# Hybrid layer: three attention variants, gated recurrences, short convolution, feed-forward block

A Trainium2 kernel in raw Bass, and a series of changes to it. Each change is traced through the code, then its result is given.

The kernel records instructions into five `Queue` objects, one per engine, and each engine's block replays its queue in order. A call returns a token, a semaphore and a count, and `wait` adds a semaphore wait only where the queue has not yet recorded one as large. `first_normed` scales columns of `X` on VectorE and splits them into `hh` on ScalarE and `hl` on GpSimd; its tokens go into `htok`, which the later projections wait on. PSUM banks and work tiles come from `Ring` objects whose buffers' `free` lists carry the tokens of the last users. Generators such as the attention units, `rg_steps` and `hgrn_steps` are advanced between the matmuls of projections, so their instructions interleave with the main line when the queues are built.

## The inputs

The reference program's inputs, by name, type and shape:

~~~text
x: float32 [1, 512, 1024]
norm_gain: float32 [1, 1024]
w_in: float32 [1, 1024, 8456]
b_forget: float32 [1, 8]
lambda_q1: float32 [1, 64]
lambda_k1: float32 [1, 64]
lambda_q2: float32 [1, 64]
lambda_k2: float32 [1, 64]
subln_gain: float32 [1, 128]
sinks: float32 [1, 8]
w_up_a: float32 [1, 512, 1024]
w_up_b: float32 [1, 512, 1024]
w_up_c: float32 [1, 512, 1024]
w_o: float32 [1, 1024, 1024]
final_gain: float32 [1024]
p_2: float32 [1, 1, 512, 256]
norm_mix_gain_2: float32 [1, 1024]
w_in_2: float32 [1, 1024, 3072]
rg_conv_w_2: float32 [1, 4, 384]
rg_conv_b_2: float32 [1, 384]
rg_w_r_2: float32 [1, 6, 64, 64]
rg_b_r_2: float32 [1, 6, 64]
rg_w_i_2: float32 [1, 6, 64, 64]
rg_b_i_2: float32 [1, 6, 64]
rg_lambda_2: float32 [1, 384]
hg_lower_bounds_2: float32 [1, 384]
sc_conv_w_2: float32 [1, 3, 256]
mix_out_gain_2: float32 [1, 1024]
w_out_2: float32 [1, 1024, 1024]
norm_ffn_gain_2: float32 [1, 1024]
ffn_w_up_2: float32 [1, 1024, 5632]
ffn_conv_w_2: float32 [1, 3, 5632]
ffn_w_down_2: float32 [1, 2816, 1024]
ple_w_proj_2: float32 [1, 256, 1024]
ple_w_gate_2: float32 [1, 1024, 1024]
final_norm_gain_2: float32 [1024]
~~~

## The kernel

This version passes the check below. Parts that the changes do not touch are left out, as marked.

~~~python
import math
from contextlib import ExitStack
import numpy as np
import concourse.bass as bass
from concourse import mybir
F32 = mybir.dt.float32
F32R = mybir.dt.float32r
U8 = mybir.dt.uint8
ALU = mybir.AluOpType
ACT = mybir.ActivationFunctionType
AXX = mybir.AxisListType.X
P = 128
T = 512
KD = 8
BLK = 4
NEG = -1.0e30
LOWEST = -3.0e38
LEVELS = [4, 8, 16, 32]
MASKS = len(LEVELS) * 128 + 512
MIDDLE = 21.84
DEEP = 3
WK = [3, 4, 5, 0, 1, 2, 6, 7]
NPAIR = 22
QA, KA, VA, GA, QB, KB, VB, GB, QC, KC, VC, FC, GC, GM = (
    0, 512, 1024, 1536, 2048, 2560, 2688, 2816, 3328, 3840, 4352, 4864, 4872, 5384)
AU, AG, BQ, BF, BV, BG, CB, CC, CV = 0, 384, 768, 1152, 1536, 1920, 2304, 2560, 2816
VEC = {}
# ... lines 28 to 36 left out
NVEC = _vec_table()
def plan_units():
    units = []
    def fm(name, col, width=P, nk=KD):
        units.append([(name, k, col, width) for k in range(nk)])
    def tm(name, col, nb):
        for k in range(KD):
            units.append([(name, k, col + P * e, P) for e in range(nb)])
# ... lines 45 to 101 left out
class Queue:
    def __init__(self, sem):
        self.sem, self.n, self.items, self.seen = sem, 0, [], {}
    def wait(self, toks):
        for tok in toks:
            if isinstance(tok, list):
                self.wait(tok)
            elif tok is not None and self.seen.get(tok[0].name, 0) < tok[1]:
                self.seen[tok[0].name] = tok[1]
                self.items.append(tok)
    def __call__(self, fn, toks=(), inc=True):
        self.wait(toks)
        self.n += inc
        self.items.append((fn, inc))
        return (self.sem, self.n)
    @property
    def last(self):
        return (self.sem, self.n)
# ... lines 120 to 130 left out
    def __init__(self, ap):
        self.ap, self.free = ap, []
class Ring:
    def __init__(self, aps):
        self.bufs, self.i = [Buf(a[:, :]) for a in aps], 0
    def next(self):
        b = self.bufs[self.i % len(self.bufs)]
        self.i += 1
        return b
def build(nc, wall, xT, pT, vec, cst, cu8, rgw, out):
    units = plan_units()
    with ExitStack() as ctx:
        base = 16512
        place = {}
        def at(name, shape, dt, off):
            return nc.alloc_sbuf_tensor_at(name, shape, dt, offset=off)
        class Area:
            def __init__(self, start):
                self.p = start
            def __call__(self, name, cols, dt=F32, size=4):
                t = at(name, [P, cols], dt, self.p)
                place[name] = self.p
                self.p += (cols * size + 63) // 64 * 64
                assert self.p <= 229368, (name, self.p)
                return t
        NR, NS = 5, 6
        LOOK = 5
# ... lines 158 to 161 left out
        CST = ar("cst", 128 * 4 + 512 + 256 + 512)
        CU8 = ar("cu8", MASKS, U8, 1)
        VECS = ar("vecs", NVEC)
        SM = ar("sm", 96)
        HH = ar("HH", KD * T, F32R)
        HL = ar("HL", KD * T, F32R)
# ... lines 168 to 172 left out
        DA = CST[:, 512:1024]
        DB = CST[:, 1024:1280]
        m64 = CST[:, 1280:1792]
        def lvmask(l):
            return CU8[:, 128 * l:128 * l + 128]
        b4mask = CU8[:, 128 * len(LEVELS):MASKS]
        def v(name, i=0, n=1):
            o = VEC[name][0] + i
            return VECS[:, o:o + n]
        pb = [ctx.enter_context(nc.psum_tensor(f"pb{i}", [P, T], F32)) for i in range(8)]
        def sem(name):
            return ctx.enter_context(nc.semaphore(name))
        PE, AC, DV, PO, SP = (Queue(sem(n)) for n in ("s_pe", "s_ac", "s_dv", "s_po", "s_sp"))
        def act(o, i, f=ACT.Copy, w=(), bias=None, scale=1.0, accum=None):
            kw = {}
            if bias is not None:
                kw["bias"] = bias
            if accum is not None:
                kw["accum_out"] = accum
            return AC(lambda e: e.activation(o, i, f, scale=scale, **kw), w)
        def tables(name):
            AC(lambda e: e.preload_act_table_set(name), inc=False)
        LNEXP, EXPTANH = "natural_log_exp_and_others", "exp_and_others"
        def tt(o, a, b, op, w=(), q=None):
            return (q or DV)(lambda e: e.tensor_tensor(o, a, b, op), w)
        def ts(o, a, s1, s2=None, op0=ALU.mult, op1=None, w=(), q=None):
            if op1 is None:
                return (q or DV)(lambda e: e.tensor_scalar(o, a, s1, None, op0), w)
            return (q or DV)(lambda e: e.tensor_scalar(o, a, s1, s2, op0, op1), w)
        def stt(o, a, s, b, op0, op1, w=()):
            return DV(lambda e: e.scalar_tensor_tensor(out=o, in0=a, scalar=s, in1=b, op0=op0, op1=op1), w)
        def addmax(o, a, b, mx, w=()):
            return DV(lambda e: e.tensor_tensor_reduce(o, a, b, 1.0, LOWEST, ALU.add, ALU.max, mx), w)
        def recip(o, a, w=()):
            return DV(lambda e: e.reciprocal(o, a), w)
        def vcopy(o, a, w=(), q=None):
            return (q or DV)(lambda e: e.tensor_copy(o, a), w)
        def scan(o, d0, d1, w=()):
            return DV(lambda e: e.tensor_tensor_scan(o, d0, d1, 0.0, ALU.mult, ALU.add), w)
        def mm(o, l, r, start=True, stop=True, w=(), inc=False, skip=False):
            return PE(lambda e: e.matmul(o, l, r, start=start, stop=stop, skip_group_check=skip), w, inc)
        def tp(o, i, w=(), inc=False):
            return PE(lambda e: e.transpose(o, i, ident), w, inc)
        dma_n = {}
        def dma(q, o, i, s, w=()):
            q.wait(w)
            q.items.append((lambda e: e.dma_start(o, i), s))
            dma_n[s.name] = dma_n.get(s.name, 0) + 16
            return (s, dma_n[s.name])
        def split(src, hi, lo, w, q=None):
            a = act(hi, src, w=w)
            b = tt(lo, src, hi.bitcast(F32), ALU.subtract, [a, *w], q or PO)
            return [a, b]
        def gain_split(src, gain, hi, lo, w):
            a = act(hi, src, w=w, scale=gain)
            b = stt(lo, src, gain, hi.bitcast(F32), ALU.mult, ALU.subtract, [a, *w])
            return [a, b]
# ... lines 230 to 232 left out
            def __init__(self):
                self.loaded, self.done, self.parts = {}, {}, {}
                self.u, self.b, self.next_split = -1, 0, 0
            def load(self, u):
                if u < len(units):
                    n = int(offs[u + 1] - offs[u])
                    self.loaded[u] = dma(SP, raw[u % NR][:, 0:n], wall[:, int(offs[u]):int(offs[u + 1])],
                                         s_raw[u % NR], [self.parts.get(u - NR)])
# ... lines 241 to 289 left out
        X = at("X", [P, KD * T], F32, arena)
        def xk(k):
            return X[:, T * k:T * k + T]
# ... lines 293 to 309 left out
        S = Ring([b[:, :] for b in pb[4:7]])
        TB = S
        YB = Ring([pb[7][:, :]])
# ... lines 313 to 318 left out
        kC = [a1(f"kC{t}", T) for t in range(4)]
        vC = [a1(f"vC{m}", T) for m in range(4)]
        qB = [a1(f"qB{t}", T) for t in range(4)]
        kB = a1("kB", T)
# ... lines 323 to 334 left out
        CQ = a1("CQ", 32)
# ... lines 336 to 338 left out
        MH = at("MH", [P, KD * T], F32R, work0)
        ML = at("ML", [P, KD * T], F32R, work0 + 4 * KD * T)
# ... lines 341 to 343 left out
        MF = at("maskf", [P, MASKS], F32, place["gms4"])
        rst, rst8, rcol = qB[3][:, :], qB[2][:, :], SM[:, 56:60]
        acc, *sqs = (at(f"sq0{i}", [P, T], F32, place[f"exB{i}"])[:, :] for i in range(3))
        sqb = Ring(sqs)
# ... lines 348 to 370 left out
        def norm_columns():
            bank = TB.next()
            for m in range(4):
                tm_ = mm(bank.ap[:, m:m + 1], rst[0:1, P * m:P * m + P], ones[0:1, 0:1], w=[trst, bank.free],
                         inc=m == 3)
            tc = vcopy(rcol, bank.ap[:, 0:4], [tm_])
            bank.free = [tc]
            return tc
        tmp = Ring([b.ap for b in sqb.bufs])
        def first_normed(ks):
            for k in ks:
                b = tmp.next()
                t1 = stt(b.ap, xk(k), v("norm_gain", k), rst, ALU.mult, ALU.mult, [trst, tacc, b.free])
                sp = split(b.ap, hh[k], hl[k], [t1])
                b.free = sp
                htok.append(sp)
            return [AC.last, DV.last, PO.last]
        background = []
        def step(n=1):
            for _ in range(n):
                while background:
                    try:
                        next(background[0])
                        break
                    except StopIteration:
                        background.pop(0)
        def drain_background():
            while background:
                step()
# ... lines 400 to 417 left out
            def pre(self):
                pass
            def late(self):
                pass
# ... lines 422 to 454 left out
        class UnitC(Unit):
            neg = {}
            def __init__(self, h, i):
                self.h, self.i, self.t, self.r = h, i, h // 2, 64 * (h % 2)
                self.width = P * (i + 1)
# ... lines 460 to 483 left out
            def normal(self):
                st = self.st.ap
                t = recip(st[:, 3:4], st[:, 2:3], [self.te])
                self.tp = ts(self.p.ap[:, 0:self.width], self.p.ap[:, 0:self.width], st[:, 3:4], w=[t])
                self.st.free = [self.tp]
            def values(self):
# ... lines 490 to 497 left out
                t = finish_values(us, [y.ap[u.r:u.r + 64, P * i:P * i + P] for u in us],
                                  [lambda j, u=u: vC[j][:, 64 * u.h:64 * u.h + 64] for u in us], tok["vC"], y.free)
                if i == 3:
                    tok["yC", self.t] = vcopy(qC[self.t][:, :], y.ap, [t, tok["scoreC", self.t]])
                    y.free = [tok["yC", self.t]]
        class UnitA(Unit):
            def __init__(self, h, i):
                self.h, self.i = h, i
                self.width = P * (i + 1)
            def pre(self):
                if self.i == 0:
                    UnitA.nb = Br.next()
                    UnitA.tn = ts(UnitA.nb.ap, DA, 2.0 ** (-2 * (self.h + 1)), w=[UnitA.nb.free])
                self.nb, self.tn = UnitA.nb, UnitA.tn
# ... lines 512 to 559 left out
                    tok["yA", h] = stt(dst, dst, subg, sq.ap, ALU.mult, ALU.mult, [t2, tok["subg"]])
                    sq.free = [tok["yA", h]]
        class UnitB(Unit):
            def __init__(self, t, s, i):
                self.t, self.r, self.i, self.h = t, 64 * s, i, t + 4 * s
                UnitB.nb = {}
                self.j0 = max(i - 1, 0)
                self.width = P * (i + 1 - self.j0)
            def pre(self):
                if self.i == 0:
                    nb = Br.next()
                    UnitB.nb[self.r] = nb, ts(nb.ap[:, 0:256], DB, 2.0 ** -(self.h + 1), w=[nb.free])
                self.nb, self.tn = UnitB.nb[self.r]
            def scores(self):
                i, r = self.i, self.r
                self.st = Sr.next()
                bank = S.next()
                t = mm(bank.ap[:, 0:self.width], qB[self.t][r:r + 64, P * i:P * i + P],
                       kB[r:r + 64, P * self.j0:P * i + P], w=[tok["qB"], tok["kB"], bank.free], inc=True)
                tok["scoreB", self.t] = t
                self.p, self.te, tm_ = self.softmax(bank, t, self.nb.ap[:, 256 - self.width:256], self.tn,
                                                    self.width, 0, v("sinks", self.h))
                self.nb.free = [self.addt]
                st = self.st.ap
                self.te2 = act(st[:, 4:5], v("sinks", self.h), ACT.Exp, [tm_], bias=st[:, 1:2])
            def normal(self):
                st, wd = self.st.ap, self.width
                t = tt(st[:, 5:6], st[:, 2:3], st[:, 4:5], ALU.add, [self.te, self.te2])
                t = recip(st[:, 3:4], st[:, 5:6], [t])
                self.tp = ts(self.p.ap[:, 0:wd], self.p.ap[:, 0:wd], st[:, 3:4], w=[t])
                self.st.free = [self.tp]
            def values(self):
                if self.r == 0:
                    UnitB.pair = self
                    return
                i = self.i
                if i == 0:
                    UnitB.y = YB.next()
                y = UnitB.y
                us = [UnitB.pair, self]
                t = finish_values(us, [y.ap[u.r:u.r + 64, P * i:P * i + P] for u in us],
                                  [lambda j, u=u: vB[:, P * (u.j0 + j) + u.r:P * (u.j0 + j) + u.r + 64] for u in us],
                                  tok["vB"], y.free)
                if i == 3:
                    tok["yB", self.t] = vcopy(qB[self.t][:, :], y.ap, [t, tok["scoreB", self.t]])
                    y.free = [tok["yB", self.t]]
        def slot(i):
            if i in (2, 5, 7):
                step()
        lam, subg = SM[:, 8:9], SM[:, 9:10]
        lam_init = 0.8 - 0.6 * math.exp(-0.3 * 0)
        lv = VEC["lam_vec"][0]
        scr = THr.bufs[0].ap
        tl = []
        for j in range(2):
            tl.append(DV(lambda e, j=j: e.tensor_tensor_reduce(
                scr[:, 64 * j:64 * j + 64], VECS[:, lv + 128 * j:lv + 128 * j + 64],
                VECS[:, lv + 128 * j + 64:lv + 128 * j + 128], 1.0, 0.0, ALU.mult, ALU.add,
                SM[:, 10 + j:11 + j]), [tvec]))
        t = act(SM[:, 12:14], SM[:, 10:12], ACT.Exp, tl)
        t = tt(SM[:, 14:15], SM[:, 12:13], SM[:, 13:14], ALU.subtract, [t])
        tok["lam"] = ts(lam, SM[:, 14:15], lam_init, op0=ALU.add, w=[t])
        tok["subg"] = ts(subg, v("subln"), 1.0 - lam_init, w=[tvec])
        def fm_tile(col, dst, scale=None, on=None, w=()):
            b = main.next()
            t = proj(b.ap, "win", col, hh, hl, htok, b.free, between=slot)
            if on is DV:
                t = vcopy(dst, b.ap, [t, *w]) if scale is None else ts(dst, b.ap, scale, w=[t, *w])
            else:
                t = act(dst, b.ap, w=[t, *w], scale=scale or 1.0)
            b.free = [t]
            return t
        def first_tile(col, ring=None, between=None):
            b = (ring or main).next()
            return b, proj(b.ap, "win", col, mh, ml, ptok, b.free, between=between)
        bk = [main.next() for _ in range(4)]
        tkc = [None] * 4
        for k in range(KD):
            hi, lo, parts, end = ws.take(("win", k, KC), 4)
            for m in range(4):
                h_, l_ = hi[:, P * m:P * m + P], lo[:, P * m:P * m + P]
                mm(bk[m].ap, h_, mh[k], start=k == 0, stop=False, w=[bk[m].free, parts[0], ptok[k][0]])
                mm(bk[m].ap, h_, ml[k], start=False, stop=False, w=[ptok[k]])
                tkc[m] = mm(bk[m].ap, l_, mh[k], start=False, stop=k == KD - 1, w=[parts[1]], inc=True)
            ws.done[ws.u] = tkc[3]
        trst, trst8 = first_norm()
        for m in range(4):
            tok["kC"] = tt(kC[m][:, :], bk[m].ap, rst, ALU.mult, [tkc[m], trst8])
            bk[m].free = [tok["kC"]]
        def query_tile(t, ring=None, between=None):
            b, tk = first_tile(QC + P * t, ring, between)
            return lambda: queries(t, b, tk)
        def queries(t, b, tk):
            tok["qC"] = tt(qC[t][:, :], b.ap, rst8, ALU.mult, [tk, trst8])
            b.free = [tok["qC"]]
        scratch = nc.dram_tensor("c_sums", (8, T), F32, kind="Internal").ap()
        def forget_sums():
            b = S.next()
            for m in range(4):
                t = mm(b.ap[0:8, P * m:P * m + P], CQ[:, 8 * m:8 * m + 8], ident, w=[tfc, b.free], inc=m == 3)
            fx, fn, fa = (GMs[i][0:8, :] for i in range(3))
            t1 = tt(fx, b.ap[0:8, :], rst[0:8, :], ALU.mult, w=[t, trst])
            b.free = [t1]
            t1 = ts(fx, fx, VECS[0:8, VEC["b_forget"][0]:VEC["b_forget"][0] + 1], op0=ALU.add, w=[t1, tvec])
            t2 = ts(fn, fx, 0.0, op0=ALU.min, w=[t1])
            t3 = stt(fa, fn, -2.0, fx, ALU.mult, ALU.add, [t2])
            t4 = act(fa, fa, ACT.Exp, [t3], scale=-1.0)
            t4 = act(fa, fa, ACT.Ln, [t4, teps], bias=one[0:8, :])
            t5 = tt(fn, fn, fa, ALU.subtract, [t4])
            tok["c"] = scan(cT[0:8, :], ones[0:8, 0:1].to_broadcast([8, T]), fn, [t5])
            t5 = ts(fx, cT[0:8, :], -1.0, w=[tok["c"]])
            tok["cw"] = dma(SP, scratch, fx, s_cw, [t5])
        t0 = query_tile(0, S)
        trc = norm_columns()
        t0()
        query_tile(1, S)()
        bs = [main.next() for _ in range(4)]
        bf = [YB.next(), *(S.next() for _ in range(3))]
        tm4 = [None] * 4
        for k in range(KD):
            hi, lo, parts, end = ws.take(("win", k, VC), 5)
            for m in range(4):
                xs = slice(P * m, P * m + P)
                for x, w_, i in ((mh, hi, 0), (mh, lo, 1), (ml, hi, 2)):
                    for b, c in ((bs[m], slice(0, 256)), (bf[m], slice(256, 520))):
                        tm4[m] = mm(b.ap[:, 0:c.stop - c.start], x[k][:, xs], w_[:, c], start=k == 0 and i == 0,
                                    stop=k == KD - 1 and i == 2, w=[b.free, parts, ptok[k]] if i == 0 else (),
                                    inc=i == 2 and b is bf[m])
            ws.done[ws.u] = tm4[3]
            first_free = first_normed([k])
        tfc = [vcopy(CQ[:, 8 * m:8 * m + 8], bf[m].ap[:, 256:264], [tm4[m]]) for m in range(4)]
        for b, c in ((bs, slice(0, 256)), (bf, slice(256, 512))):
            for m in range(4):
                tok["vC"] = act(vC[m][:, c], b[m].ap[:, 0:256], w=[tm4[m], trc, tfc[m]], scale=rcol[:, m:m + 1])
                b[m].free = [tok["vC"], tfc[m]]
        query_tile(2, None, lambda k: forget_sums() if k == 5 else None)()
        b, tm4 = first_tile(QC + P * 3)
        queries(3, b, tm4)
        bank = TB.next()
        for m in range(4):
            tk = mm(bank.ap[:, 8 * m:8 * m + 8], cT[0:8, P * m:P * m + P], ident[0:8, 0:8],
                    w=[tok["c"], bank.free], inc=m == 3)
        tok["cq"] = vcopy(CQ[:, :], bank.ap[:, 0:32], [tk])
        bank.free = [tok["cq"]]
        work_free = [tm4]
        for r in (Pr, PTr, Br, Nr, Wr):
            for b in r.bufs:
                b.free = [work_free]
        background.append(pipeline([UnitC(2 * t + s, i) for t in range(4) for i in range(4) for s in range(2)]))
        xfree = [first_free, tok["qC"]]
        tcu8 = dma(SP, MF[:, :], cu8, s_c[2])
        for t in range(4):
            tok["kA"] = fm_tile(KA + P * t, kA[t][:, :], w=xfree)
        for t in range(4):
            tok["qA"] = fm_tile(QA + P * t, qA[t][:, :], 0.125, w=xfree)
        bs = [main.next() for _ in range(4)]
        tm4 = proj_tokens(bs, "win", VA, 4, hh, hl, htok, lambda k: step(1 + k % 2))
        for m in range(4):
            tok["vA"] = act(vA[m][:, :], bs[m].ap, w=[tm4[m]])
            bs[m].free = [tok["vA"]]
        background.append(pipeline([UnitA(h, i) for h in range(4) for i in range(4)]))
        tok["kB"] = fm_tile(KB, kB[:, :])
        vt = THr.next()
        t = fm_tile(VB, vt.ap, w=[tl])
        tvt = t
        for t in range(4):
            tok["qB"] = fm_tile(QB + P * t, qB[t][:, :], 0.125, w=xfree)
            if t == 0:
                bank = TB.next()
                for m in range(4):
                    t2 = tp(bank.ap[:, P * m:P * m + P], vt.ap[:, P * m:P * m + P], [tvt, bank.free], inc=m == 3)
                vt.free = [t2]
                tok["vB"] = act(vB[:, :], bank.ap, w=[t2])
                bank.free = [tok["vB"]]
        background.append(pipeline([UnitB(t, s, i) for t in range(4) for i in range(4) for s in range(2)]))
        def gate_tile(col, y, ty, hi, lo):
            b = main.next()
            t = proj(b.ap, "win", col, hh, hl, htok, b.free, between=slot)
            th = THr.next()
            t1 = act(th.ap, b.ap, ACT.Tanh, [t, th.free], scale=0.5)
            t1 = stt(th.ap, th.ap, 1.0, b.ap, ALU.add, ALU.mult, [t1])
            b.free = [t1]
            t1 = stt(th.ap, th.ap, 0.5, y, ALU.mult, ALU.mult, [t1, ty()])
            sp = split(th.ap, hi, lo, [t1])
            th.free = sp
            return sp
        def alias(name, like):
            return at(name, [P, T], F32R, place[like])
        ygh, ygl = {}, {}
        for t in range(4):
            ygh["c", t], ygl["c", t] = alias(f"ychi{t}", f"kC{t}"), alias(f"yclo{t}", f"qC{t}")
            ygh["a", t], ygl["a", t] = alias(f"yahi{t}", f"kA{t}"), alias(f"yalo{t}", f"qA{t}")
            ygh["b", t], ygl["b", t] = exB[t], alias(f"yblo{t}", f"qB{t}")
        ygt = {}
        def need(key):
            while key not in tok:
                step()
            return tok[key]
        for t in range(4):
            need(("yC", t))
            ygt["c", t] = gate_tile(GC + P * t, qC[t][:, :], lambda t=t: tok["yC", t], ygh["c", t][:, :],
                                    ygl["c", t][:, :])
        gmt = {}
        def gm_tile(d, j, buf, free=()):
            b = main.next()
            t = proj(b.ap, "win", GM + 1024 * j + P * d, hh, hl, htok, b.free, between=slot)
            gmt[d, j] = (act(buf, b.ap, ACT.Tanh, [t, *free], scale=0.5), buf)
            b.free = [gmt[d, j][0]]
        tcu8 = vcopy(CU8[:, :], MF[:, :], [tcu8], PO)
        for d in range(3):
            for j in range(3):
                gm_tile(d, j, GMs[3 * d + j][:, :], [tcu8])
        for t in range(4):
            need(("yA", t))
            ygt["a", t] = gate_tile(GA + P * t, qA[t][:, :], lambda t=t: tok["yA", t], ygh["a", t][:, :],
                                    ygl["a", t][:, :])
        for t in range(4):
            need(("yB", t))
            ygt["b", t] = gate_tile(GB + P * t, qB[t][:, :], lambda t=t: tok["yB", t], ygh["b", t][:, :],
                                    ygl["b", t][:, :])
        drain_background()
        att_free = [AC.last, DV.last, PE.last, PO.last]
        tsp = {}
        def rg_const():
            sl, nn = SM[:, 24:27], SM[:, 27:30]
            la = v("rg_lam", 0, 3)
            t = ts(nn, la, 0.0, op0=ALU.min, w=[tvec])
            t1 = stt(sl, nn, -2.0, la, ALU.mult, ALU.add, [t])
            t1 = act(sl, sl, ACT.Exp, [t1], scale=-1.0)
            t1 = act(sl, sl, ACT.Ln, [t1], bias=one)
            t1 = tt(sl, sl, nn, ALU.subtract, [t1])
            t1 = ts(SM[:, 30:33], sl, 8.0, w=[t1])
            tsp["sp8"] = [t1, ts(SM[:, 51:54], SM[:, 30:33], -1.0, w=[t1])]
# ... lines 793 to 804 left out
        for d in range(8):
# ... lines 806 to 814 left out
            for n, j in (("c", 2), ("a", 0), ("b", 1)):
# ... lines 816 to 821 left out
                b.free = [t]
                if prev is not None:
                    t2 = tt(gb, gb, prev[0], ALU.add, [t, prev[1]])
                    prev[2].free = [t2]
# ... lines 826 to 839 left out
        def c3(x, t):
            return x[:, T * t:T * t + T]
# ... lines 842 to 846 left out
        QH = [a2(f"QH{i}", 3 * T // 2) for i in range(2)]
        hv, gs = (a2(n, 3 * T) for n in ("hv", "gs"))
        ST = [a2(f"ST{p}", 2 * T) for p in range(3)]
        sch = [a2(f"sch{t}", T, F32R) for t in range(2)]
        scl = [a2(f"scl{t}", T, F32R) for t in range(2)]
        ZP = [a2(f"zp{i}", T + 16) for i in range(2)]
        offr = Ring([a2(f"off{i}", T) for i in range(2)] + [c3(g64, i) for i in range(2)])
        RGW = at("RGW", [P, 6 * P], F32, place["cst"] + 512 * 4)
# ... lines 855 to 898 left out
        def advance(gens):
            while gens:
                try:
                    next(gens[0])
                    return
                except StopIteration:
                    gens.pop(0)
        def tick(i=1):
            if i % 2:
                ticks[0] += 1
                if ticks[0] % 2:
                    advance(gates_bg)
                advance(heads_bg)
        def tile2(col, between=tick, ring=None):
            b = (ring or m3).next()
            return b, proj(b.ap, "win2", col, hh, hl, htok, b.free, between=between)
# ... lines 915 to 990 left out
        def blocks(x, h):
            return x[:, :].rearrange("p (b two r) -> p b two r", two=2, r=h)
        def hgrn_steps():
# ... lines 994 to 996 left out
            def factors(h, src):
                i = nth[0] % 2
                nth[0] += 1
                E, qh = Es[i], QH[i]
                g, d = blocks(src, h), blocks(E, h)
                nb = 3 * T // (2 * h)
                mid = g[:, :, 0, h - 1:h].to_broadcast([P, nb, h])
                w = [tG, efree[i], fence]
                t1 = tt(d[:, :, 0, :], mid, g[:, :, 0, :], ALU.subtract, w)
                t2 = tt(d[:, :, 1, :], g[:, :, 1, :], mid, ALU.subtract, w)
                t = act(E[:, :], E[:, :], ACT.Exp, [t1, t2])
                k_ = blocks(k3, h)
                tk_ = tt(d[:, :, 0, :], d[:, :, 0, :], k_[:, :, 0, :], ALU.mult, [t], PO if nth[0] > 2 else DV)
                qv = qh[:, :].rearrange("p (b r) -> p b r", r=h)
                tq_ = tt(qv, blocks(q3, h)[:, :, 1, :], d[:, :, 1, :], ALU.mult, [t, tq, efree[i], fence])
                return h, i, [tk_, tq_]
            def base():
                i = nth[0] % 2
                nth[0] += 1
                E = Es[i]
                g = g64[:, :].rearrange("p (b r) -> p b r", r=4)
                d = E[:, :].rearrange("p (b r) -> p b r", r=4)
                mid = g[:, :, 1:2].to_broadcast([P, 3 * P, 4])
                t = tt(d, g, mid, ALU.subtract, [tG, efree[i]])
                t1 = act(g64[:, :], E[:, :], ACT.Exp, [t, tmid], bias=up_mid)
                t2 = act(E[:, :], E[:, :], ACT.Exp, [t, t1, tmid], bias=down_mid, scale=-1.0)
                tq_ = tt(g64[:, :], g64[:, :], q3[:, :], ALU.mult, [t1, tq])
                tk_ = tt(E[:, :], E[:, :], k3[:, :], ALU.mult, [t2], PO)
                return 0, i, [tk_, tq_]
# ... lines 1026 to 1042 left out
            def scores_near(part):
                h, i, tf = part
                l = LEVELS.index(h)
                E, qv = Es[i], QH[i]
                for hd in range(6):
                    p, r = hd // 2, 64 * (hd % 2)
                    bank = x5.next()
                    for m in range(4):
                        for u in range(2):
                            x0 = T * p + P * m + 64 * u
                            t = mm(bank.ap[64 * u:64 * u + 64, 32 * m:32 * m + 32], E[r:r + 64, x0:x0 + 64],
                                   qv[r:r + 64, x0 // 2:x0 // 2 + 32], w=[tf, bank.free], inc=m == 3)
                    for u in range(2):
                        rows = slice(64 * u, 64 * u + 64)
                        dst = ST[p][rows, T * (hd % 2):T * (hd % 2) + T].rearrange(
                            "p (m u b two r) -> p m u b two r", u=2, m=4, two=2, r=h)[:, :, u, :, 1, :]
                        msk = lvmask(l)[rows, :].rearrange("p (m b r) -> p m b r", m=4, r=h)
                        src = bank.ap[rows, 0:128].rearrange("p (m b r) -> p m b r", m=4, r=h)
                        tc = DV(lambda e, dst=dst, msk=msk, src=src: e.copy_predicated(dst, msk, src),
                                [t, merged[p], tcu8])
                    merged[p] = [tc]
                    bank.free = [tc]
                    if hd % 2:
                        yield
                efree[i] = [t]
            def scores_base(part):
                _, i, tf = part
                E = Es[i]
                for hd in range(6):
                    p, r = hd // 2, 64 * (hd % 2)
                    bank = x5.next()
                    for m in range(4):
                        x0 = T * p + P * m
                        t = mm(bank.ap[:, P * m:P * m + P], E[r:r + 64, x0:x0 + P], g64[r:r + 64, x0:x0 + P],
                               w=[tf, bank.free], inc=m == 3)
                    dst = ST[p][:, T * (hd % 2):T * (hd % 2) + T]
                    tc = DV(lambda e, dst=dst, src=bank.ap: e.copy_predicated(dst, b4mask, src),
                            [t, merged[p], tcu8])
                    merged[p] = [tc]
                    bank.free = [tc]
                    yield
                efree[i] = [t]
            def near_values():
                for p in range(3):
                    for m in range(4):
                        for r in (0, 64):
                            hd = 2 * p + r // 64
                            t = mm(ob[p].ap[r:r + 64, P * m:P * m + P],
                                   hv[:, 384 * m + 64 * hd:384 * m + 64 * hd + 64],
                                   ST[p][:, T * (hd % 2) + P * m:T * (hd % 2) + P * m + P], start=m == 0,
                                   stop=False, w=[merged[p], thv, ob[p].free], inc=m == 3, skip=True)
                    yield
            def far(part, last):
                h, i, tf = part
                E, qv = Es[i], QH[i]
                pairs = [(0, 0, 2, 2), (1, 0, 2, 2)] if h == 256 else [(0, 0, 1, 1), (2, 1, 3, 1)]
                late = []
                for hd in range(6):
                    p, r = hd // 2, 64 * (hd % 2)
                    x0 = T * p
                    bank = x4.next()
                    off = 0
                    for s, c0, t0, n in pairs:
                        t = mm(bank.ap[:, off:off + P * n], E[r:r + 64, x0 + P * s:x0 + P * s + P],
                               qv[r:r + 64, x0 // 2 + P * c0:x0 // 2 + P * (c0 + n)], w=[tf, bank.free],
                               inc=True)
                        off += P * n
                    sc = offr.next()
                    tc = act(sc.ap[:, 0:off], bank.ap[:, 0:off], w=[t, sc.free, fence])
                    bank.free = [tc]
                    late.append((hd, sc, tc))
                    if len(late) > 2:
                        far_values(p - 1, late[0:2], pairs, last)
                        late = late[2:]
                    yield
                efree[i] = [t]
                far_values(2, late, pairs, last)
                yield
            def far_values(p, both, pairs, last):
                off = 0
                for s, c0, t0, n in pairs:
                    for hd, sc, tc in both:
                        r = 64 * (hd % 2)
                        t = mm(ob[p].ap[r:r + 64, P * t0:P * (t0 + n)], hv[:, 384 * s + 64 * hd:384 * s + 64 * hd + 64],
                               sc.ap[:, off:off + P * n], start=False, stop=last, w=[both[0][2], both[1][2], thv],
                               inc=True, skip=True)
                    off += P * n
                for hd, sc, tc in both:
                    sc.free = [t]
                if last:
                    tok["ho", p] = t
            parts = [factors(64, g512)]
            yield
            parts.append(factors(32, g64))
            yield
            for h in (16, 8, 4, 0):
                yield from (scores_64 if h == 16 else scores_near)(parts.pop(0))
                parts.append(factors(h, g64) if h else base())
                yield
                if not h:
                    yield
            yield from scores_near(parts.pop(0))
            parts.append(factors(128, g512))
            yield
            yield
            yield from scores_base(parts.pop(0))
            parts.append(factors(256, g512))
            yield
            for b, o in zip(offr.bufs[2:], range(2)):
                b.free = efree
            yield
            yield
            yield from near_values()
            yield
            yield from far(parts.pop(0), False)
            yield from far(parts.pop(0), True)
        heads_bg.append(hgrn_steps())
        bs = [x5.next() for _ in range(4)]
        tm4 = proj_tokens(bs, "win2", BV, 3, hh, hl, htok,
                          lambda k: advance(heads_bg) if k in (0, 1, 3, 6) else None)
        for m in range(4):
            t = act(hv[:, 384 * m:384 * m + 384], bs[m].ap[:, 0:384], w=[tm4[m], trc2, fence],
                    scale=rcol2[:, m:m + 1])
            bs[m].free = [t]
            thv.append(t)
        tu = []
        for t in range(3):
            b, tk_ = tile2(AU + P * t, tick if t else None)
            z = zr.next()
            tz = tt(z.ap[:, 16:16 + T], b.ap, r3, ALU.mult, w=[tk_, z.free])
            b.free = [tz]
            u = c3(U3, t)
            cw = VEC["rg_cw"][0] + 4 * t
            tt_ = ts(u, z.ap[:, 16:16 + T], VECS[:, cw + 3:cw + 4], v("rg_cb", t), ALU.mult, ALU.add, [tz, fence])
            for j in range(3):
                tt_ = stt(u, z.ap[:, 13 + j:13 + j + T], VECS[:, cw + j:cw + j + 1], u, ALU.mult, ALU.add, [tt_])
            z.free = [tt_]
            tu.append(tt_)
        def rg_steps():
            tr_, ti_ = [], []
            for t in range(3):
                for g, dst, lst in ((0, A3, tr_), (1, B3, ti_)):
                    b = x5.next()
                    tm_ = mm(b.ap, RGW[:, P * (2 * t + g):P * (2 * t + g) + P], c3(U3, t),
                             w=[tu[t], trw, b.free], inc=True)
                    ta = act(c3(dst, t), b.ap, ACT.Tanh, [tm_, tsp["hb"], fence],
                             bias=SM[:, 33 + 3 * g + t:34 + 3 * g + t], scale=0.5)
                    b.free = [ta]
                    lst.append(ts(c3(dst, t), c3(dst, t), 0.5, 0.5, ALU.mult, ALU.add, [ta]))
                yield
            for t in range(3):
                a, bb, u, g = c3(A3, t), c3(B3, t), c3(U3, t), c3(G3, t)
                t1 = act(g, a, ACT.Tanh, [tr_[t], tsp["sp8"], fence], scale=SM[:, 30 + t:31 + t])
                t2 = act(a, a, ACT.Exp, [t1], scale=SM[:, 51 + t:52 + t])
                t3 = tt(bb, bb, u, ALU.mult, [ti_[t]])
                t4 = act(u, a, ACT.Square, [t2, t3])
                t4 = stt(g, u, 1.0, g, ALU.add, ALU.mult, [t4, t1])
                tr_[t], ti_[t] = [t2], [t3, t4]
                yield
            t = act(G3[:, :], G3[:, :], ACT.Sqrt, [ti_[0], ti_[1], ti_[2]])
            tables(EXPTANH)
            for i in range(3):
                t1 = tt(c3(B3, i), c3(B3, i), c3(G3, i), ALU.mult, [t])
                tok["rg", i] = scan(c3(U3, i), c3(A3, i), c3(B3, i), [t1, tr_[i]])
                yield
        gates_bg.append(rg_steps())
        YMH, YML = {}, {}
        ytok = {}
        txb = []
        def residual():
            k = len(txb)
            t = act(xk(k), xk(k), w=[htok[k], ty[k]], scale=fg(k))
            txb.append(tt(xk(k), xk(k), r1, ALU.mult, [t, tr1], PO))
        scy = [at(f"scy{t}", [P, T], F32, place[f"scl{t}"])[:, :] for t in range(2)]
        scc = [at(f"scc{t}", [P, T], F32, place[f"sch{t}"])[:, :] for t in range(2)]
        cc, cz = [], []
        for t in range(2):
            b, tk_ = tile2(CC + P * t)
            t1 = tt(scc[t], b.ap, r6, ALU.mult, [tk_, tr6, fence])
            b.free = [t1]
            cc.append(t1)
            residual()
        for t in range(2):
            b, tk_ = tile2(CV + P * t)
            z = zr.next()
            t1 = tt(z.ap[:, 16:16 + T], b.ap, scc[t], ALU.mult, [tk_, cc[t], z.free])
            b.free = [t1]
            y = scy[t]
            cw = VEC["sc_cw"][0] + 3 * t
            t1 = ts(y, z.ap[:, 16:16 + T], VECS[:, cw + 2:cw + 3], w=[t1, fence])
            for j in range(2):
                t1 = stt(y, z.ap[:, 14 + j:14 + j + T], VECS[:, cw + j:cw + j + 1], y, ALU.mult, ALU.add, [t1])
            z.free = [t1]
            cz.append(tt(y, y, r3, ALU.mult, [t1], PO))
            residual()
        while gates_bg:
            tick()
        tgs = []
        for t in range(3):
# ... lines 1242 to 1275 left out
        def head_norms(items):
            for i in range(len(items) + 1):
# ... lines 1278 to 1284 left out
                if i:
                    k_, src_, dst_, sq_, t_, tf_, gate_ = last
                    t1 = stt(dst_, src_, v("mix_gain", k_), sq_, ALU.mult, ALU.mult, [tf_, t_, hfree])
                    if gate_ is not None:
                        t1 = tt(dst_, dst_, gate_, ALU.mult, [t1, tgs])
                    ytok[k_] = split(dst_, mixh[k_], mixl[k_], [t1, hfree, t_], DV if k_ in (3, 4, 5) else PO)
# ... lines 1291 to 1310 left out
        def later(gen):
            yield
            yield from gen
        heads_bg.append(later(head_norms(sc_items)))
        win2_free = [PE.last]
        def wout(b, d, ks, first, last, between=None):
            return proj(b.ap, "wout", P * d, mixh, mixl, ytok, b.free, ks, first=first, last=last, between=between)
        wb = [m3.next() for _ in range(3)]
        for ks in (WK[:3], WK[3:6]):
            while not all(k in ytok for k in ks):
                tick()
            for d in range(3):
# ... lines 1323 to 1366 left out
        FH = [a3(f"fh{j}", T, F32R) for j in range(NPAIR)]
        FL = [a3(f"fl{j}", T, F32R) for j in range(NPAIR)]
# ... lines 1369 to 1407 left out
        PR = at("PR", [P, 2 * T], F32, ffn_work)
        PH = at("PH", [P, 2 * T], F32R, ffn_work + 8 * T)
        PL = at("PL", [P, 2 * T], F32R, ffn_work + 16 * T)
# ... lines 1411 to 1434 left out
        PPA = a4("PP", KD * T)
        PP = [PPA[:, T * d:T * d + T] for d in range(8)]
# ... lines 1437 to 1474 left out
        H = T // 2
# ... lines 1476 to 1485 left out
        def half_embed(half, d, b, t):
            c = cs[half]
            t1 = tx67[half, d] = embed(b, d, t, c)
            tsq[half, d] = act(sq67[d - 6][:, c], xk(d)[:, c], ACT.Square, [t1, sq67_free[d - 6]])
# ... lines 1490 to 1522 left out
        def _(eng):
            SP.replay(eng)
        @block.scalar
        def _(eng):
            AC.replay(eng)
        @block.vector
        def _(eng):
            DV.replay(eng)
        @block.gpsimd
        def _(eng):
            PO.replay(eng)
        @block.tensor
        def _(eng):
            PE.replay(eng)
def constants():
# ... lines 1538 to 1551 left out
    for h in LEVELS:
        t = np.arange(64).reshape(-1, 2, h)[:, 1, :].ravel()[None, :]
        m = (s % 64 // (2 * h) == t // (2 * h)) & (s % (2 * h) < h)
        u8.append(np.tile(m, (1, 4)))
    t = np.arange(P)[None, :]
    u8.append(np.tile((s // 4 == t // 4) & (s <= t), (1, 4)))
    return np.ascontiguousarray(cst), np.ascontiguousarray(np.concatenate(u8, 1).astype(np.float32))
def kernel(**inputs):
# ... lines 1560 to 1573 left out
    def cols(a):
        return a.reshape(-1, P).T
    def rep(a):
        return _np.tile(a.reshape(1, -1), (P, 1))
    bf = _np.tile(g["b_forget"][0], P // 8).reshape(P, 1)
# ... lines 1579 to 1598 left out
    for n, a in arrays.items():
        arrays[n] = _np.ascontiguousarray(a)
        aps.append(nc.dram_tensor(f"in_{n}", a.shape, _mybir.dt.from_np(a.dtype), kind="ExternalInput").ap())
    out = nc.dram_tensor("outT", (1024, T), _mybir.dt.float32, kind="ExternalOutput").ap()
# ... lines 1603 to 1606 left out
~~~

## The check

Each version is built for the chip and then run in the instruction-level simulator with its race detector on. The run must end, and the outputs must be finite and agree with the reference within bounds. A version can fail by a data race (a PSUM bank conflict among them), a semaphore race, a deadlock, NaN or inf, wrong values, a read of memory that it has not written, or a refusal by the build. The simulator fills memory that was never written with NaN and refuses most reads of bytes that still belong to an earlier tile.

## Change 1, to the kernel above

~~~diff
--- before.py
+++ after.py
@@ -652,6 +652,7 @@
         def queries(t, b, tk):
             tok["qC"] = tt(qC[t][:, :], b.ap, rst8, ALU.mult, [tk, trst8])
             b.free = [tok["qC"]]
+            return first_normed((2 * t, 2 * t + 1))
         scratch = nc.dram_tensor("c_sums", (8, T), F32, kind="Internal").ap()
         def forget_sums():
             b = S.next()
@@ -686,15 +687,14 @@
                                     stop=k == KD - 1 and i == 2, w=[b.free, parts, ptok[k]] if i == 0 else (),
                                     inc=i == 2 and b is bf[m])
             ws.done[ws.u] = tm4[3]
-            first_free = first_normed([k])
         tfc = [vcopy(CQ[:, 8 * m:8 * m + 8], bf[m].ap[:, 256:264], [tm4[m]]) for m in range(4)]
         for b, c in ((bs, slice(0, 256)), (bf, slice(256, 512))):
             for m in range(4):
-                tok["vC"] = act(vC[m][:, c], b[m].ap[:, 0:256], w=[tm4[m], trc, tfc[m]], scale=rcol[:, m:m + 1])
+                tok["vC"] = act(vC[m][:, c], b[m].ap[:, 0:256], w=[tm4[m], trc], scale=rcol[:, m:m + 1])
                 b[m].free = [tok["vC"], tfc[m]]
         query_tile(2, None, lambda k: forget_sums() if k == 5 else None)()
         b, tm4 = first_tile(QC + P * 3)
-        queries(3, b, tm4)
+        first_free = queries(3, b, tm4)
         bank = TB.next()
         for m in range(4):
             tk = mm(bank.ap[:, 8 * m:8 * m + 8], cT[0:8, P * m:P * m + P], ident[0:8, 0:8],
@@ -1139,11 +1139,8 @@
                 yield from (scores_64 if h == 16 else scores_near)(parts.pop(0))
                 parts.append(factors(h, g64) if h else base())
                 yield
-                if not h:
-                    yield
             yield from scores_near(parts.pop(0))
             parts.append(factors(128, g512))
-            yield
             yield
             yield from scores_base(parts.pop(0))
             parts.append(factors(256, g512))
~~~

The change moves the `first_normed` calls from the VC loop into `queries`, drops `tfc[m]` from the waits of the `vC` copies, and removes two yields from `hgrn_steps`. Two things are to be checked: whether the ScalarE and VectorE accesses to each `bf[m]` bank are kept apart, and whether `htok` and `first_free` cover the moved writes of `hh`, `hl` and reads of `X`.

`bf` is `[YB.next(), *(S.next() for _ in range(3))]`, so `bf[0]` is `pb[7]`. `tfc[0]` is a VectorE `vcopy` of columns 256:264 of that bank. The `bf` pass of the `vC` loop is a ScalarE `act` on columns 0:256 of the same bank. Both wait for `tm4[0]`. The `act` adds only `trc`, the `rcol` copy recorded before the VC loop, and ScalarE's latest VectorE wait before it, for the `stt` of column 3 in `queries(1)`, also names an instruction recorded ahead of `tfc[0]`. The four `bs` copies in front take time but order nothing. Once TensorE finishes, both engines may read `pb[7]` together. The Trainium skill's page on PSUM counts two reads of one bank and quadrant as a collision, disjoint columns included.

`queries(0)` to `queries(3)` append two entries each, so `htok` holds columns 0 to 7 in order before the first `fm_tile`. `first_free` is taken after the last `stt` and split, so it covers the reads of `X`. That place holds; the version breaks at the `bf[0]` bank.

Verdict: it fails with a data race.

Result: the version failed with a data race.

~~~text
PsumBankConflict: PSUM bank conflict (core 0): Activation READ(pb7) and the earlier DVE READ(pb7) both use PSUM bank 7, partitions 0-31, and nothing orders them: the earlier instruction is DVE instruction #46 and engine Activation is only synchronized with DVE instructions through #45. Two engines may not access one 2048-byte PSUM bank within the same 32-partition quadrant at the same time, reads included and whether or not their bytes overlap (here partitions 0-127 on DVE and 0-127 on Activation): the bank is one single-ported RAM per partition and the hardware does not arbitrate. On trn2 the NEFF runs to completion and NRT reports TRAINIUM_NC_ERROR_TYPE_PSUM_COLLISION (NRT_EXEC_COMPLETED_WITH_ERR, code 1004), a colliding read can return corrupted data and a colliding Activation or DVE write is mostly dropped; measured for every pairing of a PE write, an Activation read or write and a DVE read or write in one block, clean across quadrants and across banks. Order the two with a semaphore wait, or put them on different banks. (neuron-cc's scheduler fences such pairs, in a pass concourse does not run; Tile serializes the accesses to each PSUM bank.)
[cut]
~~~

## Change 2, to the kernel above

~~~diff
--- before.py
+++ after.py
@@ -652,6 +652,7 @@
         def queries(t, b, tk):
             tok["qC"] = tt(qC[t][:, :], b.ap, rst8, ALU.mult, [tk, trst8])
             b.free = [tok["qC"]]
+            return first_normed((2 * t, 2 * t + 1))
         scratch = nc.dram_tensor("c_sums", (8, T), F32, kind="Internal").ap()
         def forget_sums():
             b = S.next()
@@ -690,7 +691,7 @@
         tfc = [vcopy(CQ[:, 8 * m:8 * m + 8], bf[m].ap[:, 256:264], [tm4[m]]) for m in range(4)]
         for b, c in ((bs, slice(0, 256)), (bf, slice(256, 512))):
             for m in range(4):
-                tok["vC"] = act(vC[m][:, c], b[m].ap[:, 0:256], w=[tm4[m], trc, tfc[m]], scale=rcol[:, m:m + 1])
+                tok["vC"] = act(vC[m][:, c], b[m].ap[:, 0:256], w=[tm4[m], trc], scale=rcol[:, m:m + 1])
                 b[m].free = [tok["vC"], tfc[m]]
         query_tile(2, None, lambda k: forget_sums() if k == 5 else None)()
         b, tm4 = first_tile(QC + P * 3)
~~~

The change adds a returned `first_normed((2 * t, 2 * t + 1))` call to `queries`, keeps the one in the VC loop, and removes `tfc[m]` from the waits of the `vC` copies. Two things are to be checked: whether `htok[k]` and `first_free` cover every write of `hh[k]` and read of `X`, and whether `vcopy` and `act` never access a `bf[m]` bank together.

`queries(0)` and `queries(1)` append `htok` entries 0 to 3, the VC loop appends 4 to 11 for columns 0 to 7, and `queries(2)` and `queries(3)` append 12 to 15 for columns 4 to 7. Entry 4 therefore names column 0, while `hh[4]` is last written under entry 12, so the `kA` projection has a fault here. `first_free` also misses the last `X` reads, but ScalarE's own splits wait for them ahead of its copies into `kA`.

`bf[0]` is the `YB` bank, `pb[7]`. VectorE's `tfc[0]` reads its columns 256:264 and ScalarE's `act` into `vC[0][:, 256:512]` reads its columns 0:256. Both wait for `tm4[0]`; the `act` adds `trc`, recorded before the VC loop. ScalarE's newest VectorE wait is for the `stt` of column 7, recorded before `tfc[0]`. Nothing orders the two reads, and the Trainium skill's page on PSUM makes overlapping reads of one bank by two engines a collision.

The bank fault is met first: the `vC` copies precede `queries(2)`, the rewrite of `hh[4]` and every `kA` matmul.

Verdict: it fails with a data race.

Result: the version failed with a data race.

~~~text
PsumBankConflict: PSUM bank conflict (core 0): Activation READ(pb7) and the earlier DVE READ(pb7) both use PSUM bank 7, partitions 0-31, and nothing orders them: the earlier instruction is DVE instruction #54 and engine Activation is only synchronized with DVE instructions through #53. Two engines may not access one 2048-byte PSUM bank within the same 32-partition quadrant at the same time, reads included and whether or not their bytes overlap (here partitions 0-127 on DVE and 0-127 on Activation): the bank is one single-ported RAM per partition and the hardware does not arbitrate. On trn2 the NEFF runs to completion and NRT reports TRAINIUM_NC_ERROR_TYPE_PSUM_COLLISION (NRT_EXEC_COMPLETED_WITH_ERR, code 1004), a colliding read can return corrupted data and a colliding Activation or DVE write is mostly dropped; measured for every pairing of a PE write, an Activation read or write and a DVE read or write in one block, clean across quadrants and across banks. Order the two with a semaphore wait, or put them on different banks. (neuron-cc's scheduler fences such pairs, in a pass concourse does not run; Tile serializes the accesses to each PSUM bank.)
[cut]
~~~

## Change 3, to the kernel above

This one passes the check and is taken as given; a later change starts from it.

~~~diff
--- before.py
+++ after.py
@@ -1139,11 +1139,8 @@
                 yield from (scores_64 if h == 16 else scores_near)(parts.pop(0))
                 parts.append(factors(h, g64) if h else base())
                 yield
-                if not h:
-                    yield
             yield from scores_near(parts.pop(0))
             parts.append(factors(128, g512))
-            yield
             yield
             yield from scores_base(parts.pop(0))
             parts.append(factors(256, g512))
~~~

## Change 4, on top of change 3

~~~diff
--- before.py
+++ after.py
@@ -652,6 +652,7 @@
         def queries(t, b, tk):
             tok["qC"] = tt(qC[t][:, :], b.ap, rst8, ALU.mult, [tk, trst8])
             b.free = [tok["qC"]]
+            return first_normed((2 * t, 2 * t + 1))
         scratch = nc.dram_tensor("c_sums", (8, T), F32, kind="Internal").ap()
         def forget_sums():
             b = S.next()
@@ -686,7 +687,6 @@
                                     stop=k == KD - 1 and i == 2, w=[b.free, parts, ptok[k]] if i == 0 else (),
                                     inc=i == 2 and b is bf[m])
             ws.done[ws.u] = tm4[3]
-            first_free = first_normed([k])
         tfc = [vcopy(CQ[:, 8 * m:8 * m + 8], bf[m].ap[:, 256:264], [tm4[m]]) for m in range(4)]
         for b, c in ((bs, slice(0, 256)), (bf, slice(256, 512))):
             for m in range(4):
@@ -694,7 +694,7 @@
                 b[m].free = [tok["vC"], tfc[m]]
         query_tile(2, None, lambda k: forget_sums() if k == 5 else None)()
         b, tm4 = first_tile(QC + P * 3)
-        queries(3, b, tm4)
+        first_free = queries(3, b, tm4)
         bank = TB.next()
         for m in range(4):
             tk = mm(bank.ap[:, 8 * m:8 * m + 8], cT[0:8, P * m:P * m + P], ident[0:8, 0:8],
~~~

The change moves the `first_normed` calls from the VC loop into `queries`, two columns per call, and takes `first_free` from the last call. Two things are to be checked: whether entries are appended to `htok` in the order in which `proj` indexes them, and whether nothing overwrites `X`, `rst` or the `tmp` buffers before the later `first_normed` calls have read them.

`queries` is called for t = 0, 1, 2, 3 in that order, and each call hands `(2 * t, 2 * t + 1)` to `first_normed`, which appends one entry per column. `htok` thus holds eight entries, entry k for column k, and all are appended before the first `fm_tile(KA + P * t, ...)`. Each entry is the pair from `split`: ScalarE's write of `hh[k]` and GpSimd's write of `hl[k]`.

`kA` and `qA`, eight tiles of 512 columns, are written with `w=xfree`, and so is `qB`, whose tile 3 is `rst`. `xfree` now holds `first_free` from `queries(3)`, that is `AC.last`, `DV.last` and `PO.last` after the `stt` and split of column 7, so those writes come after every read of `X` and `rst` here. `vC`, now written ahead of the last of these reads, comes behind `kC` in `a1`, and the kernel already fills `kC` while it still needs `X`. `tmp` has two buffers; each `stt` waits for `b.free`, which from the third column on holds the two split tokens of the column two places earlier. The buffers lie on `exB`, and `gate_tile` writes `exB` from a projection that has itself waited for `htok`. The `vC` copies keep `tfc[m]`, so the `bf` banks stay ordered. Both places hold.

Verdict: it passes the check.

Result: the version passed the check.

## Change 5, to the kernel above

~~~diff
--- before.py
+++ after.py
@@ -690,7 +690,7 @@
         tfc = [vcopy(CQ[:, 8 * m:8 * m + 8], bf[m].ap[:, 256:264], [tm4[m]]) for m in range(4)]
         for b, c in ((bs, slice(0, 256)), (bf, slice(256, 512))):
             for m in range(4):
-                tok["vC"] = act(vC[m][:, c], b[m].ap[:, 0:256], w=[tm4[m], trc, tfc[m]], scale=rcol[:, m:m + 1])
+                tok["vC"] = act(vC[m][:, c], b[m].ap[:, 0:256], w=[tm4[m], trc], scale=rcol[:, m:m + 1])
                 b[m].free = [tok["vC"], tfc[m]]
         query_tile(2, None, lambda k: forget_sums() if k == 5 else None)()
         b, tm4 = first_tile(QC + P * 3)
~~~

The change removes `tfc[m]` from the waits of the `act` copies that write `vC`, leaving `tm4[m]` and `trc`. Two things are to be checked: whether the `vcopy` into `CQ` and the `act` into `vC` never access the same `bf[m]` bank at once, and whether the remaining waits order each `vC` write after all earlier accesses of its bytes.

`bf[0]` comes from `YB`, whose one bank is `pb[7]`. `tfc[0]` is a `vcopy` on VectorE that reads columns 256:264 of it; the `bf` pass of the loop is an `act` on ScalarE that reads columns 0:256. Each waits for `tm4[0]`, the last VC matmul into that bank. The `act` also waits for `trc`, the copy into `rcol` made before the VC loop. ScalarE's latest VectorE wait comes from `first_normed([7])`, whose split waits for the `stt` of column 7; `tfc[0]` is recorded after that `stt`. No wait puts the `act` behind the `vcopy`, so the two may read the bank in the same cycles. The Trainium skill's page on PSUM states that two engines on one bank and quadrant collide, reads against reads and disjoint columns included.

The eight `vC` writes cover disjoint halves, 0:256 and 256:512, and run on ScalarE's FIFO queue. `tm4[m]` and `trc` order them after their sources are complete, and `finish_values` is given `tok["vC"]`, the last of them. That place is in order; the version breaks at the bank reads.

Verdict: it fails with a data race.

Result: the version failed with a data race.

~~~text
PsumBankConflict: PSUM bank conflict (core 0): Activation READ(pb7) and the earlier DVE READ(pb7) both use PSUM bank 7, partitions 0-31, and nothing orders them: the earlier instruction is DVE instruction #50 and engine Activation is only synchronized with DVE instructions through #49. Two engines may not access one 2048-byte PSUM bank within the same 32-partition quadrant at the same time, reads included and whether or not their bytes overlap (here partitions 0-127 on DVE and 0-127 on Activation): the bank is one single-ported RAM per partition and the hardware does not arbitrate. On trn2 the NEFF runs to completion and NRT reports TRAINIUM_NC_ERROR_TYPE_PSUM_COLLISION (NRT_EXEC_COMPLETED_WITH_ERR, code 1004), a colliding read can return corrupted data and a colliding Activation or DVE write is mostly dropped; measured for every pairing of a PE write, an Activation read or write and a DVE read or write in one block, clean across quadrants and across banks. Order the two with a semaphore wait, or put them on different banks. (neuron-cc's scheduler fences such pairs, in a pass concourse does not run; Tile serializes the accesses to each PSUM bank.)
[cut]
~~~
